# A change to a kernel

A Trainium2 kernel in raw Bass. Each change is traced through the code before it is run; then its result is given, and at the end why.

## The inputs

From the reference program:

~~~python
D_MODEL = 2048
BATCH = 1
SEQ = 256
DEPTH = 1
HEAD_DIM = 128
N_HEADS = 4
BRANCH_WIDTH = N_HEADS * HEAD_DIM
N_BRANCHES = 4
DIFF_DIM = HEAD_DIM // 2
IDX_HEADS = 16
IDX_DIM = 64
TOPK_MAX = 256
DILATED_CONFIGS = ((128, 1), (512, 4), (2048, 16))
N_BUCKETS = 32
MAX_DISTANCE = 2048
BLOCK_Q = 128
RMS_EPS = 1e-6
N_BIAS_HEADS = 3 * N_HEADS
QKV_COLS = 3 * BRANCH_WIDTH
IN_SIZES = (N_BRANCHES * BRANCH_WIDTH, N_BRANCHES * D_MODEL, QKV_COLS, IDX_HEADS * IDX_DIM,
            IDX_DIM, IDX_HEADS, QKV_COLS, N_HEADS, QKV_COLS, QKV_COLS)
IN_OFFSETS = tuple(int(o) for o in np.cumsum(IN_SIZES)[:-1])
N_IN = int(sum(IN_SIZES))
MIX_WIDTH = D_MODEL
GROUP_WIDTH = MIX_WIDTH // 4
N_HEADS_PER_MIXER = GROUP_WIDTH // HEAD_DIM
CHUNK = 128
SHORT_CONV = 3
CONFORMER_CONV = 31
POOL_WINDOWS = (2, 4, 8, 16)
POOL_GROUP = GROUP_WIDTH // len(POOL_WINDOWS)
D_FF = ((8 * D_MODEL // 3 + 255) // 256) * 256
PLE_DIM = 256
EPS = 1e-6
A_COLS = 2 * GROUP_WIDTH
def setup_inputs(seed=0):
    out = dict(first_inputs(seed))
    for name, value in second_inputs(seed + 1).items():
        if name != "x":
            out[name + "_2"] = value
    return out
def setup_inputs(seed=0):
    import zlib
    import numpy as np
    out = dict(_drawn_inputs(seed))
    spreads = {}
    factors = {'diff_lk1': 5.892,
     'diff_lq2': 6.225,
     'diff_subln_w': 3.534,
     'sgu_ln_g_2': 6.134,
     'sgu_ln_b_2': 33.152,
     'sgu_b_2': 4.474,
     'cf_conv_b_2': 5.005,
     'cf_ln_g_2': 3.726,
     'cf_ln_b_2': 8.0,
     'norm_ple_g_2': 34.9,
     'pool_scale_2': 3.158,
     'norm_ffn_g_2': 3.449}
    for name, (base, spread) in spreads.items():
        noise = np.random.default_rng([zlib.crc32(name.encode()), seed]).standard_normal(out[name].shape)
        drawn = base * np.exp(spread * noise) if base else spread * noise
        out[name] = jnp.asarray(drawn.astype(out[name].dtype))
    for name, factor in factors.items():
        out[name] = (out[name] * factor).astype(out[name].dtype)
    return out
~~~

## The kernel

This version passes the check below. Parts that the changes do not touch are left out, as marked.

~~~python
from contextlib import ExitStack
import numpy as np
import concourse.bass as bass
from concourse import mybir
F32 = mybir.dt.float32
F32R = mybir.dt.float32r
I32 = mybir.dt.int32
ACT = mybir.ActivationFunctionType
ALU = mybir.AluOpType
AX = mybir.AxisListType
NEG = -1.0e30
TAKEN = -3.0e38
EPS = 1e-6
R = 5
H = 4
AHEAD = 3
WARM = 5
CHUNK = 7
UNIT = 2048
GELU = float(0.044715 * np.sqrt(2 / np.pi))
WIDE, NARROW = slice(0, 256), slice(256, 384)
# ... lines 22 to 32 left out
class Group:
    def __init__(self, number, name, kind, W, cols, parts, first):
        self.number, self.name, self.kind, self.W, self.cols, self.parts = number, name, kind, W, cols, parts
        self.first, self.last = first, first + len(parts) - 1
        self.by_act = name[0] in ("narrow", "qi", "v", "q", "gate", "v2", "scc", "proj", "ple")
# ... lines 38 to 40 left out
def plan(A):
    groups, units = [], []
    def group(name, kind, W, cols, parts):
        g = Group(len(groups), name, kind, W, cols, parts, len(units))
        groups.append(g)
# ... lines 46 to 54 stand in the diff
        group(("q", i), "T", w_in, base, K16)
        group(("k", i), "T", w_in, base + 512, K16)
    for f in range(4):
        for b in range(4):
            group(("gate", 4 * f + b), "N", w_in, 2048 + 2048 * b + 512 * f, K16)
            group(("branch", 4 * f + b), "N", A["w_branch"][0, b], 512 * f, [[(k, 4 * b + k) for k in range(4)]])
    for f in range(4):
        group(("out", f), "N", A["w_out"][0], 512 * f, K16)
    for h in range(2):
        group(("cf", h), "T", w_in2, (2560 + 256 * h, 3072 + 256 * h), K16)
    group(("v2", 0), "N", w_in2, 512, K16)
    for name, col in (("u2", 0), ("zd", 3584), ("scc", 2048), ("sch", 1024), ("bg", 1536)):
        group((name, 0), "T", w_in2, col, K16)
    for f in range(4):
        group(("out2", f), "N", A["w_out_2"][0], 512 * f, [K16[q] for q in MIX_ORDER])
    def down(js, turn):
        for f in range(4):
            group(("down", 4 * turn + f), "N", A["w_down_2"][0], 512 * f,
                  [[(4 * j + k, 4 * (j % 4) + k) for k in range(4)] for j in js])
    for j in range(11):
        group(("fg", j), "N", A["w_gate_2"][0], 512 * j, K16)
        if j in (4, 8):
            down(range(j - 4, j), j // 4 - 1)
        group(("fu", j), "N", A["w_up_2"][0], 512 * j, K16)
    for f in range(4):
        group(("proj", f), "N", A["w_ple_proj_2"][0], 512 * f, [[(0, 0), (1, 1)]])
    down((8, 9, 10), 2)
    for f in range(4):
        group(("ple", f), "N", A["w_ple_gate_2"][0], 512 * f, K16)
# ... lines 84 to 88 left out
def build_hybrid(nc, A, C, out, scratch):
    with ExitStack() as ctx:
        def sem(name):
            return ctx.enter_context(nc.semaphore(name))
        def sb(name, shape, dt=F32, where=None):
            return (where or ctx).enter_context(nc.sbuf_tensor(name, shape, dt))
        hi = [sb(f"hi{i}", [128, UNIT], F32R) for i in range(H)]
        raw, lo = [], []
        for i in range(R):
            with ExitStack() as here:
                raw.append(sb(f"raw{i}", [128, UNIT], F32, here))
            lo.append(sb(f"lo{i}", [128, UNIT], F32R))
        XH = sb("XH", [128, 16, 256], F32R)
        XL = sb("XL", [128, 16, 256], F32R)
        YH = sb("YH", [128, 16, 256], F32R)
        YL = sb("YL", [128, 16, 256], F32R)
        ID = sb("ID", [128, 128])
# ... lines 106 to 116 left out
        with ExitStack() as p1:
            X0 = sb("X0", [128, 2, 2048], F32, p1)
# ... lines 119 to 185 left out
        psA = ctx.enter_context(nc.psum_tensor("psA", [128, 2, 1024], F32))
        psB = ctx.enter_context(nc.psum_tensor("psB", [128, 2, 1024], F32))
# ... lines 188 to 191 left out
        quads = [c4(x) for x in (psA[:, 0, :], psA[:, 1, :], psB[:, 0, :], psB[:, 1, :])]
        SPREAD = psB[:, 1, 0:64].rearrange("p (t c) -> p t c", t=2)
        FB, ssp, NW, rx, w0 = small(4), small(4), small(16), small(2), small(2)
# ... lines 195 to 201 left out
        r1, sr, v2, w2_, rr_, hr2, r2h, hr3, r5 = [small(2) for _ in range(9)]
        gm, gv, gy, gw = small(8), small(8), small(8), small(8)
        FC = small(64)
        WI2 = WI.rearrange("p (t c) -> p t c", t=2)
# ... lines 206 to 211 stand in the diff
        id_landed, vr_landed, rb_landed, oh_landed, fc_landed = [sem(n + "_landed") for n in ("id", "vr", "rb", "oh", "fc")]
        rb_filled, zeros_made, squares_made, rx_made = sem("rb_filled"), sem("zeros_made"), sem("squares_made"), sem("rx_made")
        rd_made, rx_spread, rx_copied, ki_made = sem("rd_made"), sem("rx_spread"), sem("rx_copied"), sem("ki_made")
        nw_turned, nw_made, x_turned, xh_made, xl_made = [sem(n) for n in ("nw_turned", "nw_made", "x_turned", "xh_made", "xl_made")]
        vec_turned, vec_made, sub_made = sem("vec_turned"), sem("vec_made"), sem("sub_made")
        bias_dotted, bias_made, bias_out, bt_landed = [sem(n) for n in ("bias_dotted", "bias_made", "bias_out", "bt_landed")]
        z_tanh = sem("z_tanh")
        spread_done, wi_made, ff_made = sem("spread_done"), sem("wi_made"), sem("ff_made")
        lam_dot, lam_exp = sem("lam_dot"), sem("lam_exp")
        index_dotted, relu_made, index_added = sem("index_dotted"), sem("relu_made"), sem("index_added")
        softlog_made, ls_made, cum_dotted, cq_made = [sem(n) for n in ("softlog_made", "ls_made", "cum_dotted", "cq_made")]
        lsb_made, cum2_dotted, nm_made = sem("lsb_made"), sem("cum2_dotted"), sem("nm_made")
        logits_dotted, logits_read, max_made, exp_made = [sem(n) for n in ("logits_dotted", "logits_read", "max_made", "exp_made")]
        probs_turned, probs_copied, comb_made = sem("probs_turned"), sem("probs_copied"), sem("comb_made")
        values_dotted, heads_read, subsq_made, diff_scaled = [sem(n) for n in ("values_dotted", "heads_read", "subsq_made", "diff_scaled")]
        flip_turned, flip_high, flip_low = sem("flip_turned"), sem("flip_high"), sem("flip_low")
        merged_made, fw_landed = sem("merged_made"), sem("fw_landed")
        xr_landed = [sem(f"xr_landed{i}") for i in range(4)]
        ss1_made, h_made, ss2_made, ss3_made, ss4_made, ss5_made = [sem(n) for n in (
            "ss1_made", "h_made", "ss2_made", "ss3_made", "ss4_made", "ss5_made")]
        srd_made, sb_dotted, sb_made = sem("srd_made"), sem("sb_dotted"), sem("sb_made")
        ln_landed, bs_landed, pw_landed, sw_landed = [sem(n + "_landed") for n in ("ln", "bs", "pw", "sw")]
        sw_turned, sw_made = sem("sw_turned"), sem("sw_made")
        cf_tanh, conv_taps, cm_dotted, cm_made, ca_centered, cv_squared = [sem(n) for n in (
            "cf_tanh", "conv_taps", "cm_dotted", "cm_made", "ca_centered", "cv_squared")]
        var_dotted, ca_normed, cn_tanh, cn_made = [sem(n) for n in ("var_dotted", "ca_normed", "cn_tanh", "cn_made")]
        gelu_sq, gelu_in, gelu_th = sem("gelu_sq"), sem("gelu_in"), sem("gelu_th")
        sgu_mean, sgu_sq, sgu_scale, sgu_norm, sgu_v_made = [sem(n) for n in (
            "sgu_mean", "sgu_sq", "sgu_scale", "sgu_norm", "sgu_v_made")]
        spatial_dotted, sgu_made, pool_ready, pool_dotted = [sem(n) for n in (
            "spatial_dotted", "sgu_made", "pool_ready", "pool_dotted")]
        mix_high, mix_low, short_taps = sem("mix_high"), sem("mix_low"), sem("short_taps")
        ffn_scales, p_landed, p_turned, ph_made, pt_made = [sem(n) for n in (
            "ffn_scales", "p_landed", "p_turned", "ph_made", "pt_made")]
        fg_tanh, ple_scale, ple_tanh, ple_sum, fg_landed = [sem(n) for n in (
            "fg_tanh", "ple_scale", "ple_tanh", "ple_sum", "fg_landed")]
        r5_made, scaled_act, scaled_dve, out_stored = [sem(n) for n in ("r5_made", "scaled_act", "scaled_dve", "out_stored")]
        groups, units = plan(A)
        n_units = len(units)
# ... lines 251 to 257 stand in the diff
        def done(name):
            return named[name].last + 1
# ... lines 260 to 270 stand in the diff
        TURN3 = {347 + 3 * f: f for f in range(4)}
        TURNH = {named[("fu", j)].last + 2: j for j in range(11)}
        TAPS = [(j, c) for j in range(31) for c in range(2)]
        CONV = {177 + 9 * h + i: (h, TAPS[2 + CHUNK * i if i else 0:2 + CHUNK * i + CHUNK]) for h in range(2) for i in range(9)}
# ... lines 275 to 288 left out
        def vec(name):
            return A[name].rearrange("a (r c) -> (a r) c", c=128)
        def cols(f):
            return X[:, :, 512 * f:512 * f + 512]
        def scale_cols(gcol, f):
            return [VC[:, gcol + 4 * f + k:gcol + 4 * f + k + 1] for k in range(4)]
# ... lines 295 to 305 stand in the diff
                places = [(g.cols, 512)] if isinstance(g.cols, int) else [(c, 256) for c in g.cols or ()]
                if g.kind == "narrow":
                    places = [(12800, 80), (14416, 4)]
                width = sum(n for _, n in places)
                dst = raw[slot][:, 0:nk * width].rearrange("p (k n) -> p k n", k=nk)
                if u >= R:
                    e.wait_ge(unit_done, u - R + 1)
                at = 0
                for c, n in places:
                    e.dma_start(dst[:, :, at:at + n], w[:, :, c:c + n]).then_inc(raw_landed[slot], 16)
# ... lines 316 to 320 left out
        def gpsimd_program(e):
            for dst, src in ((VR[0:16, :], vec("norm_w")), (VR[16:32, :], vec("norm_mix_g_2")),
# ... lines 323 to 325 left out
                             (VR[80:81, :], A["diff_subln_w"]),
                             (VR[81:93, :], A["sc_conv_w_2"].rearrange("a j (r c) -> (a j r) c", c=128)),
                             (CR[:, :], A["cf_conv_w_2"].rearrange("a j (r c) -> (a j r) c", c=128)),
# ... lines 329 to 331 left out
            e.dma_start(RB[0:32, :], A["rel_bias"]).then_inc(rb_landed, 16)
            for dst, src in ((OH[0:33, :, :], C["c_oh"]), (CM[:, :], C["c_cm"]), (FB, rows(A["fox_b_f"], 4)),
                             (LQ[:, 0:64], rows(A["diff_lq1"], 64)), (LQ[:, 64:128], rows(A["diff_lk1"], 64)),
                             (LQ[:, 128:192], rows(A["diff_lq2"], 64)), (LQ[:, 192:256], rows(A["diff_lk2"], 64))):
# ... lines 336 to 343 left out
            for f in range(4):
                e.dma_start(cols(f), xv[:, :, 512 * f:512 * f + 512]).then_inc(xr_landed[f], 16)
                if f == 0:
                    e.dma_start(FW[:, :], rows(A["final_norm_w"], 2048)).then_inc(fw_landed, 16)
            e.wait_ge(unit_done, done(("out", 3)))
            e.wait_ge(srd_made, 1)
            e.dma_start(LG[:, 0, :], rows(A["sgu_ln_g_2"], 512)).then_inc(ln_landed, 16)
            e.dma_start(LG[:, 1, :], rows(A["sgu_ln_b_2"], 512)).then_inc(ln_landed, 16)
            e.dma_start(BS[:, :], A["sgu_b_2"].rearrange("a h t -> a (h t)")).then_inc(bs_landed, 16)
            e.dma_start(PW[:, :, :], A["pool_w_2"][0].rearrange("g c d -> c g d")).then_inc(pw_landed, 16)
            e.dma_start(B[:, 1, 0:512].rearrange("p (h s) -> p h s", h=4),
                        A["sgu_w_2"][0].rearrange("h t s -> t h s")).then_inc(sw_landed, 16)
            e.wait_ge(unit_done, done(("out2", 3)))
            e.dma_start(PP[:, :, :], A["p_2"][0, 0].rearrange("(t p) c -> p t c", p=128)).then_inc(p_landed, 16)
            e.wait_ge(unit_done, done(("down", 11)))
            e.dma_start(FG[:, :], rows(A["final_norm_g_2"], 2048)).then_inc(fg_landed, 16)
        def tensor_program(e):
# ... lines 361 to 364 left out
            def operand(name):
# ... lines 366 to 371 left out
                return XH, XL
            def await_operand(g, i):
                name, n = g.name
                if name == "narrow":
                    e.wait_ge(xl_made, 2 * i + 2)
                elif name in ("qi", "z", "v", "q", "k", "gate"):
                    e.wait_ge(xl_made, i + 1)
# ... lines 379 to 392 left out
                else:
                    e.wait_ge(flip_low, THIRD + i + 1)
            def unit(u):
                g, i = units[u]
# ... lines 397 to 403 stand in the diff
                    e.wait_ge(bank_act if before.by_act else bank_dve, before.freed)
# ... lines 405 to 410 stand in the diff
                    elif g.kind == "N":
                        c = slice(512 * j, 512 * j + 512)
                        for t in range(2):
                            s = slice(128 * t, 128 * t + 128)
                            x = three(ps[:, 512 * t:512 * t + 512], (AH[:, kb, s], AL[:, kb, s]), (hh[:, c], ll[:, c]), first, last)
                    else:
                        for c in range(4):
                            s = slice(512 * j + 128 * c, 512 * j + 128 * c + 128)
                            x = three(ps[:, 256 * c:256 * c + 256], (hh[:, s], ll[:, s]), (AH[:, kb, :], AL[:, kb, :]),
                                      first and c % 2 == 0, last)
                x.then_inc(unit_done, 1)
            def flip(src, pair):
                ps = c4(psB[:, pair, :])
                for k in range(4):
# ... lines 425 to 442 stand in the diff
                e.transpose(psB[:, 1, 0:93], VR[:, :], ID[0:93, 0:93])
                e.transpose(psB[:, 1, 512:636], CR[:, :], ID[0:124, 0:124]).then_inc(vec_turned, 1)
            def biases():
                e.wait_ge(rb_landed, 16)
# ... lines 447 to 450 left out
            def spread():
                e.wait_ge(bank_act, freed(("narrow", 0)))
                e.wait_ge(bias_made, 1)
                e.wait_ge(vec_made, 1)
                for t in range(2):
                    e.transpose(SPREAD[:, t, 0:20], KI[64:84, 128 * t:128 * t + 128], ID[64:84, 64:84])
                e.matmul(psB[64:128, 0, 0:256], ID[0:64, 0:64], KI[0:64, :], start=True, stop=True).then_inc(spread_done, 1)
# ... lines 458 to 482 left out
            def attend(b, i):
                h = value_of(b, i)
                if h is not None:
                    n, hs = HEAD0[b] + h, slice(128 * h, 128 * h + 128)
# ... lines 487 to 500 left out
                if turn:
# ... lines 502 to 509 left out
                    for c in range(3):
                        x = e.transpose(PT[:, 128 * c:128 * c + 128], PB[:, src, 128 * c:128 * c + 128], ID[:, :])
# ... lines 512 to 552 left out
                        x = e.matmul(o, ONE[0:1, :], BS[0:1, 128 * h:128 * h + 128], start=False, stop=True)
                x.then_inc(spatial_dotted, 1)
            def channel_sum(dst, src, counted):
                for c in range(4):
# ... lines 557 to 573 stand in the diff
                if u in ATTEND:
                    attend(*ATTEND[u])
                if u in ATTENDED:
                    attended(ATTENDED[u])
# ... lines 578 to 586 left out
                if u == 175:
                    e.wait_ge(sw_landed, 16)
                    e.wait_ge(sb_made, 1)
                    for h in range(4):
                        x = e.transpose(psB[:, 0, 128 * h:128 * h + 128], B[:, 1, 128 * h:128 * h + 128], ID[:, :])
# ... lines 592 to 610 left out
                if u == 221:
# ... lines 612 to 614 left out
                    for k in range(2):
                        for t in range(2):
                            x = e.transpose(ps[:, k, 128 * t:128 * t + 128], PP[:, t, 128 * k:128 * k + 128], ID[:, :])
# ... lines 618 to 624 left out
                    e.wait_ge(bank_dve, freed(("down", 8 + TURN3[u])))
                    turn_h(THIRD + TURN3[u], TURN3[u])
            e.wait_ge(zeros_made, 1)
            for _ in range(WARM):
# ... lines 629 to 635 stand in the diff
                if u == 193:
                    spatial()
        def scalar_program(e):
            steps = [0]
# ... lines 640 to 643 left out
            def split(u):
                g, i = units[u]
                m = 672 if g.kind == "narrow" else 512 * len(g.parts[i])
                e.wait_ge(raw_landed[u % R], landed[u])
# ... lines 648 to 653 stand in the diff
                if isinstance(scale, float):
                    e.activation(dst, ps, ACT.Copy, scale=scale).then_inc(flip_high, 1)
                else:
                    for k in range(4):
                        x = e.activation(dst[:, k, :], ps[:, k, :], ACT.Copy, scale=scale[k])
                    x.then_inc(flip_high, 1)
            def squares(f, src, dst, made):
                fs = slice(512 * f, 512 * f + 512)
# ... lines 662 to 665 left out
            def input_squares(half):
                for t in range(2):
                    n = 2 * half + t
                    e.wait_ge(x_landed[2 * t + half], 16)
                    if n:
# ... lines 671 to 683 stand in the diff
                    hs = slice(128 * h, 128 * h + 128)
                    e.wait_ge(values_dotted, HEAD0[b] + h + 1)
                    if h == 0:
                        e.wait_ge(flip_turned, 2)
                    for t in range(2):
                        ob = OB[:, 128 * t:128 * t + 128]
                        e.activation(YN[:, t, hs], ob, ACT.Copy)
# ... lines 691 to 694 left out
                if turn:
# ... lines 696 to 700 left out
                    e.activation(PS[:, h % 2, :], PT, ACT.Copy).then_inc(probs_copied, 1)
# ... lines 702 to 726 left out
                e.wait_ge(gelu_in, n)
                e.activation(t, t, ACT.Tanh, scale=GELU).then_inc(gelu_th, 1)
            def part_high(src, block, scale):
                e.activation(YH[:, 4 * block:4 * block + 4, :], src, ACT.Copy, scale=scale).then_inc(mix_high, 1)
# ... lines 731 to 753 stand in the diff
                    e.wait_ge(index_dotted, h + 1)
# ... lines 755 to 766 stand in the diff
                    attend(*ATTEND[u])
                if u in ATTENDED:
                    b = ATTENDED[u]
                    if b == 2:
# ... lines 771 to 775 left out
                if u == 172:
                    e.wait_ge(sb_dotted, 1)
                    e.activation(SB[:, :], psB[:, 0, 0:256], ACT.Copy).then_inc(sb_made, 1)
                if u in TURN1:
                    f = TURN1[u]
                    high(FIRST + f, XH[:, 4 * f:4 * f + 4, :], 1, scale_cols(16, f))
                if u in (176, 185):
                    h = (176, 185).index(u)
                    cs = slice(2 * h, 2 * h + 2)
# ... lines 785 to 812 left out
                if u == 196:
                    e.wait_ge(cm_dotted, 1)
                    e.activation(ST[:, 0, :], psB[:, 0, 0:256], ACT.Copy, scale=1.0 / 512).then_inc(cm_made, 1)
                    e.wait_ge(ca_centered, 1)
                    e.activation(CB[:, :, :], CA[:, :, :], ACT.Square).then_inc(cv_squared, 1)
                if u == 197:
                    e.wait_ge(pool_dotted, 1)
                    for g in range(4):
                        x = e.activation(YH[:, 12 + g, :], c4(psB[:, 1, :])[:, g, :], ACT.Copy, scale=VC[:, 76 + g:77 + g])
# ... lines 822 to 831 left out
                if u in TURN2:
                    f = TURN2[u]
                    high(SECOND + f, XH[:, 4 * f:4 * f + 4, :], 1, scale_cols(32, f))
                if u == 221:
                    e.wait_ge(p_turned, 1)
                    e.activation(PH[:, :, :], psB[:, 0, 0:512].rearrange("p (k t) -> p k t", k=2), ACT.Copy).then_inc(ph_made, 1)
# ... lines 838 to 840 left out
                if u in TURN3:
                    f = TURN3[u]
                    high(THIRD + f, XH[:, 4 * f:4 * f + 4, :], 1, scale_cols(48, f))
            def post(g):
                name, n = g.name
                ps = bank(g)
                def take(dst):
                    e.wait_ge(unit_done, g.last + 1)
                    e.activation(dst, ps, ACT.Copy).then_inc(bank_act, 1)
                if name == "narrow":
                    e.wait_ge(unit_done, g.last + 1)
                    e.activation(KI[0:84, :], ps[0:84, 0:256], ACT.Copy).then_inc(bank_act, 1)
# ... lines 853 to 862 left out
                elif name == "v":
# ... lines 864 to 866 left out
                    e.activation(V2[:, n % 2, 0, :], ps[:, 0:512], ACT.Copy, scale=rx[:, 0:1])
                    e.activation(V2[:, n % 2, 1, :], ps[:, 512:1024], ACT.Copy, scale=rx[:, 1:2]).then_inc(bank_act, 1)
# ... lines 869 to 886 left out
                elif name == "v2":
                    e.wait_ge(unit_done, g.last + 1)
                    e.wait_ge(srd_made, 1)
                    e.activation(B[:, 0, 0:512], ps[:, 0:512], ACT.Copy, scale=sr[:, 0:1])
                    e.activation(B[:, 0, 512:1024], ps[:, 512:1024], ACT.Copy, scale=sr[:, 1:2]).then_inc(bank_act, 1)
# ... lines 892 to 910 left out
                elif name == "proj":
                    e.wait_ge(unit_done, g.last + 1)
                    e.activation(PJ[:, :, 512 * n:512 * n + 512], ps.rearrange("p (t n) -> p t n", t=2), ACT.Copy).then_inc(bank_act, 1)
                elif name == "ple":
                    fs = slice(512 * n, 512 * n + 512)
# ... lines 916 to 924 left out
                    finish(e.activation(JK, X[:, 0, fs], ACT.Square, accum_out=ss5[:, n:n + 1]))
                    e.wait_ge(ple_sum, 2 * n + 2)
                    e.activation(JK, X[:, 1, fs], ACT.Square, accum_out=ss5[:, 4 + n:5 + n]).then_inc(ss5_made, 1)
            e.dma_start(ID[:, :], C["c_id"]).then_inc(id_landed, 16)
# ... lines 929 to 944 stand in the diff
                    post(g)
            e.wait_ge(r5_made, 1)
            e.activation(PJ[:, 0, 0:1024], PJ[:, 0, 0:1024], ACT.Copy, scale=r5[:, 0:1]).then_inc(scaled_act, 1)
            e.wait_ge(scaled_act, 1)
            e.dma_start(outv[:, 0, 0:1024], PJ[:, 0, 0:1024]).then_inc(out_stored, 16)
        def vector_program(e):
# ... lines 951 to 972 left out
            def split(u):
                g, i = units[u]
                m = 672 if g.kind == "narrow" else 512 * len(g.parts[i])
                e.wait_ge(hi_made, u + 1)
                e.tensor_tensor(lo[u % R][:, 0:m], raw[u % R][:, 0:m], hi[u % H][:, 0:m].bitcast(F32),
                                ALU.subtract).then_inc(lo_made, 1)
            def low(n, dst, dstH, pair, scale):
                ps, dH = c4(psB[:, pair, :]), dstH.bitcast(F32)
                e.wait_ge(flip_high, n + 1)
                if isinstance(scale, float):
                    e.scalar_tensor_tensor(out=dst, in0=ps, scalar=scale, in1=dH, op0=ALU.mult,
                                           op1=ALU.subtract).then_inc(flip_low, 1)
                else:
                    for k in range(4):
                        x = e.scalar_tensor_tensor(out=dst[:, k, :], in0=ps[:, k, :], scalar=scale[k], in1=dH[:, k, :],
                                                   op0=ALU.mult, op1=ALU.subtract)
                    x.then_inc(flip_low, 1)
            def input_scales():
# ... lines 991 to 994 left out
                for t in range(2):
                    x = e.tensor_scalar(RD[:, 128 * t:128 * t + 128], ID[:, :], rx[:, t:t + 1], None, ALU.mult)
                x.then_inc(rd_made, 1)
                finish(e.tensor_tensor(rw, rx, rx, ALU.mult))
                e.tensor_scalar(rw, rw, 1.0 / 32, None, ALU.mult)
                e.tensor_scalar(rq, rx, 128 ** -0.5, None, ALU.mult)
                e.tensor_scalar(rd, rx, 64 ** -0.5, None, ALU.mult)
# ... lines 1002 to 1015 stand in the diff
                e.wait_ge(oh_landed, 7 * 16)
                e.wait_ge(bias_dotted, 1)
                finish(e.tensor_tensor(w, q4[:, :, 0, :], q4[:, :, 1, :], ALU.mult))
                e.tensor_reduce(s2, w, AX.X, ALU.add).then_inc(lam_dot, 1)
                e.wait_ge(lam_exp, 1)
                finish(e.scalar_tensor_tensor(out=lam, in0=pr[:, 1:2], scalar=-0.2, in1=pr[:, 0:1],
                                              op0=ALU.add, op1=ALU.subtract))
# ... lines 1023 to 1039 left out
            def forget_head(h):
# ... lines 1041 to 1047 left out
                e.scalar_tensor_tensor(out=NM[:, h, 0:256], in0=L[i][:, 0:256], scalar=cq[:, 4 + h:5 + h],
                                       in1=rev(CM[:, :], 255, 256), op0=ALU.subtract, op1=ALU.subtract)
                e.scalar_tensor_tensor(out=NM[:, h, 256:384], in0=L[i][:, 0:128], scalar=cq[:, h:h + 1],
                                       in1=rev(CM[:, :], 127, 128), op0=ALU.subtract, op1=ALU.subtract).then_inc(nm_made, 1)
            def attend(b, i):
                h = value_of(b, i)
                if h is not None and b != 2:
                    hs, z = slice(128 * h, 128 * h + 128), Z2[:, b % 2]
# ... lines 1056 to 1082 left out
                if i < len(jobs(b)):
# ... lines 1084 to 1089 left out
                    if b == 1:
                        e.wait_ge(nm_made, 4)
                        e.scalar_tensor_tensor(out=LB[:, k, WIDE], in0=L[k][:, WIDE], scalar=scale[:, 1:2], in1=NM[:, h, WIDE],
                                               op0=ALU.mult, op1=ALU.subtract)
                        e.scalar_tensor_tensor(out=LB[:, k, NARROW], in0=L[k][:, NARROW], scalar=scale[:, 0:1],
                                               in1=NM[:, h, NARROW], op0=ALU.mult, op1=ALU.subtract).then_inc(logits_read, 1)
# ... lines 1096 to 1107 left out
            def diff_norm():
# ... lines 1109 to 1116 left out
                for t in range(2):
                    for h in range(4):
                        hs = slice(128 * h, 128 * h + 128)
# ... lines 1120 to 1122 left out
            def mix_scales():
# ... lines 1124 to 1134 left out
                for t in range(2):
                    x = e.tensor_scalar(ST[:, 0, 128 * t:128 * t + 128], ID[:, :], sr[:, t:t + 1], None, ALU.mult)
                x.then_inc(srd_made, 1)
            def conv_start(h):
                cs = slice(2 * h, 2 * h + 2)
# ... lines 1140 to 1159 left out
            def part_low(src, block, scale, n):
                e.wait_ge(mix_high, n)
                e.scalar_tensor_tensor(out=YL[:, 4 * block:4 * block + 4, :], in0=src, scalar=scale,
                                       in1=YH[:, 4 * block:4 * block + 4, :].bitcast(F32), op0=ALU.mult,
                                       op1=ALU.subtract).then_inc(mix_low, 1)
# ... lines 1165 to 1170 left out
            def pool_means():
# ... lines 1172 to 1176 left out
                for g, (S, n) in enumerate(((P1, 2), (P2, 4), (P1, 8), (P2, 16))):
                    finish(e.tensor_tensor(S[:, g, 16:32], S[:, g, 16:32], FC[:, 16 * g:16 * g + 16], ALU.mult))
                    x = e.scalar_tensor_tensor(out=w4[:, g, :], in0=S[:, g, 16:272], scalar=1.0 / n, in1=PA[:, g, 16:272],
                                               op0=ALU.mult, op1=ALU.subtract)
                x.then_inc(pool_ready, 1)
# ... lines 1182 to 1192 stand in the diff
                        x = e.scalar_tensor_tensor(out=FF[:, 4 * t:4 * t + 4], in0=SPREAD[:, t, 16:20], scalar=rx[:, t:t + 1],
                                                   in1=FB, op0=ALU.mult, op1=ALU.add)
# ... lines 1195 to 1216 stand in the diff
                    attend(*ATTEND[u])
                if u == 70:
                    diff_norm()
                if u in ATTENDED:
                    b = ATTENDED[u]
                    bs = slice(4 * b, 4 * b + 4)
# ... lines 1223 to 1232 left out
                if u in TURN1:
                    f = TURN1[u]
                    low(FIRST + f, XL[:, 4 * f:4 * f + 4, :], XH[:, 4 * f:4 * f + 4, :], 1, scale_cols(16, f))
# ... lines 1236 to 1271 left out
                if u == 196:
                    e.wait_ge(cm_made, 1)
                    e.tensor_tensor(CA[:, :, :], CA[:, :, :], over(ST[:, 0, :], 4), ALU.subtract).then_inc(ca_centered, 1)
                if u == 197:
                    e.wait_ge(mix_high, 2)
                    for g in range(4):
                        x = e.scalar_tensor_tensor(out=YL[:, 12 + g, :], in0=c4(psB[:, 1, :])[:, g, :], scalar=VC[:, 76 + g:77 + g],
                                                   in1=YH[:, 12 + g, :].bitcast(F32), op0=ALU.mult, op1=ALU.subtract)
# ... lines 1280 to 1308 left out
                if u in TURN2:
                    f = TURN2[u]
                    low(SECOND + f, XL[:, 4 * f:4 * f + 4, :], XH[:, 4 * f:4 * f + 4, :], 1, scale_cols(32, f))
# ... lines 1312 to 1318 left out
                if u == 221:
                    e.wait_ge(ph_made, 1)
                    e.tensor_tensor(PL[:, :, :], psB[:, 0, 0:512].rearrange("p (k t) -> p k t", k=2), PH[:, :, :].bitcast(F32),
                                    ALU.subtract).then_inc(pt_made, 1)
                if u in TURNH:
                    j = TURNH[u]
                    js = slice(4 * (j % 4), 4 * (j % 4) + 4)
                    low(HIDDEN + j, YL[:, js, :], YH[:, js, :], 1, 1.0)
                if u in TURN3:
                    f = TURN3[u]
                    low(THIRD + f, XL[:, 4 * f:4 * f + 4, :], XH[:, 4 * f:4 * f + 4, :], 1, scale_cols(48, f))
# ... lines 1330 to 1335 left out
            def post(g):
# ... lines 1337 to 1361 left out
                elif name == "out":
                    e.wait_ge(unit_done, g.last + 1)
                    e.wait_ge(xr_landed[n], 16)
                    e.tensor_tensor(cols(n), cols(n), ps.rearrange("p (t n) -> p t n", t=2), ALU.add).then_inc(bank_dve, 1)
                    e.wait_ge(ss1_made, n + 1)
                    e.wait_ge(fw_landed, 16)
                    e.tensor_tensor(cols(n), cols(n), over(FW[:, 512 * n:512 * n + 512], 2), ALU.mult).then_inc(h_made, 1)
                elif name == "cf":
                    cs = slice(2 * n, 2 * n + 2)
# ... lines 1371 to 1395 left out
                elif name == "out2":
                    e.wait_ge(unit_done, g.last + 1)
                    for t in range(2):
                        c = slice(512 * n, 512 * n + 512)
# ... lines 1400 to 1415 left out
                elif name == "down":
# ... lines 1417 to 1419 left out
                    e.tensor_tensor(cols(f), cols(f), ps.rearrange("p (t n) -> p t n", t=2), ALU.add).then_inc(bank_dve, 1)
                elif name == "ple":
                    fs = slice(512 * n, 512 * n + 512)
# ... lines 1423 to 1430 left out
                                               op1=ALU.add).then_inc(ple_sum, 1)
                    e.wait_ge(ple_sum, 2 * n + 2)
                    e.wait_ge(fg_landed, 16)
                    finish(e.tensor_tensor(PJ[:, :, fs], cols(n), over(FG[:, fs], 2), ALU.mult))
# ... lines 1435 to 1447 stand in the diff
                    post(g)
            e.wait_ge(ss5_made, 4)
            row_sums(ss5, v2)
            mean_eps(v2, 2048)
# ... lines 1452 to 1470 left out
def _constants():
# ... lines 1472 to 1477 left out
    for n in range(384):
        if d[n] < 0 or d[n] > 255:
            oh[32, :, n] = NEG
            continue
# ... lines 1482 to 1495 left out
_INS = ["x", "norm_w", "w_in", "fox_b_f", "diff_lq1", "diff_lk1", "diff_lq2", "diff_lk2", "diff_subln_w", "w_branch",
# ... lines 1497 to 1500 left out
def kernel(**inputs):
# ... lines 1502 to 1507 left out
    for name in _INS:
        a = _np.ascontiguousarray(inputs[name])
        arrays[f"in_{name}_dram"] = a
        ins[name] = nc.dram_tensor(f"in_{name}_dram", a.shape, _mybir.dt.from_np(a.dtype), kind="ExternalInput").ap()
    for name, a in _constants().items():
        arrays[f"in_{name}_dram"] = a
        consts[name] = nc.dram_tensor(f"in_{name}_dram", a.shape, _mybir.dt.float32, kind="ExternalInput").ap()
    out = nc.dram_tensor("out_0_dram", (1, 256, 2048), _mybir.dt.float32, kind="ExternalOutput").ap()
    scratch = nc.dram_tensor("scratch_dram", (12, 384), _mybir.dt.float32, kind="Internal").ap()
# ... lines 1517 to 1519 left out
~~~

## The check

Each version is built for the chip and then run in the instruction-level simulator with its race detector on. The run must end, and the outputs must be finite and agree with the reference within bounds. A version can fail by a data race, a semaphore race, a deadlock, NaN or inf, wrong values, a read of memory that it has not written, or a refusal by the build. The simulator fills memory that was never written with NaN and refuses most reads of bytes that still belong to an earlier tile.

## Change 1, to the kernel above

~~~diff
--- before.py
+++ after.py
@@ -46,9 +46,9 @@
         for i in range(len(parts)):
             units.append((g, i))
     w_in, w_in2 = A["w_in"][0], A["w_in_2"][0]
-    group(("narrow", 0), "narrow", w_in, None, [[(8 * q + k, 8 * q + k) for k in range(8)] for q in range(2)])
     group(("qi", 0), "T", w_in, 11776, K16)
     group(("qi", 1), "T", w_in, 12288, K16)
+    group(("narrow", 0), "narrow", w_in, None, [[(8 * q + k, 8 * q + k) for k in range(8)] for q in range(2)])
     for i, base in enumerate((10240, 12880, 14420, 15956)):
         group(("z", i), "N", w_in, 512 * i, K16)
         group(("v", i), "N", w_in, base + 1024, K16)
@@ -206,6 +206,7 @@
         ls2 = ls.rearrange("p (t c) -> p t c", t=2)
         raw_landed = [sem(f"raw_landed{i}") for i in range(R)]
         hi_made, lo_made, unit_done = sem("hi_made"), sem("lo_made"), sem("unit_done")
+        first_high, first_low = sem("first_high"), sem("first_low")
         bank_act, bank_dve = sem("bank_act"), sem("bank_dve")
         act_step, dve_step = sem("act_step"), sem("dve_step")
         x_landed = [sem(f"x_landed{i}") for i in range(4)]
@@ -251,7 +252,7 @@
         named = {g.name: g for g in groups}
         landed, total_landed = [], [0] * R
         for u, (g, _) in enumerate(units):
-            total_landed[u % R] += 32 if g.kind == "narrow" or not isinstance(g.cols, (int, type(None))) else 16
+            total_landed[u % R] += 64 if u == 0 else 32 if g.kind == "narrow" or not isinstance(g.cols, (int, type(None))) else 16
             landed.append(total_landed[u % R])
         def freed(name):
             return named[name].freed
@@ -260,11 +261,11 @@
         def bank(g):
             return psA[:, g.number % 2, :]
         MERGED, FIRST, SECOND, HIDDEN, THIRD = 4, 8, 12, 16, 27
-        HEADS = {11 + n: (2 * n, 2 * n + 1) for n in range(8)}
-        TOPK = {20 + n: (2 * n, 2 * n + 1) for n in range(4)}
-        FORGET = {26 + h: h for h in range(4)}
-        ATTEND = {s + i: (b, i) for b, s, n in ((0, 31, 6), (1, 43, 6), (2, 59, 11), (3, 75, 6)) for i in range(n)}
-        ATTENDED = {37: 0, 49: 1, 71: 2, 81: 3}
+        HEADS = {12 + n: (2 * n, 2 * n + 1) for n in range(8)}
+        TOPK = {21 + n: (2 * n, 2 * n + 1) for n in range(4)}
+        FORGET = {27 + h: h for h in range(4)}
+        ATTEND = {s + i: (b, i) for b, s, n in ((0, 32, 6), (1, 43, 6), (2, 59, 11), (3, 75, 6)) for i in range(n)}
+        ATTENDED = {38: 0, 49: 1, 71: 2, 81: 3}
         MERGE = {95 + 20 * f: f for f in range(4)}
         TURN1 = {160 + 4 * f: f for f in range(4)}
         TURN2 = {208 + 4 * f: f for f in range(4)}
@@ -295,11 +296,19 @@
         outv = out[0].rearrange("(t p) n -> p t n", p=128)
         xv = A["x"][0].rearrange("(t p) n -> p t n", p=128)
         def sync_program(e):
-            for c in range(2):
+            def input_half(c):
                 for t in range(2):
                     s = slice(1024 * c, 1024 * c + 1024)
                     e.dma_start(X0[:, t, s], A["x"][0, 128 * t:128 * t + 128, s]).then_inc(x_landed[2 * t + c], 16)
+            input_half(0)
+            w = A["w_in"][0].rearrange("(k p) n -> p k n", p=128)
+            for k in range(4):
+                e.dma_start(raw[0][:, 512 * k:512 * k + 512], w[:, k, 11776:12288]).then_inc(raw_landed[0], 16)
             for u, (g, i) in enumerate(units):
+                if u == 0:
+                    continue
+                if u == 2:
+                    input_half(1)
                 slot, part = u % R, g.parts[i]
                 k0, nk = part[0][0], len(part)
                 w = g.W.rearrange("(k p) n -> p k n", p=128)[:, k0:k0 + nk, :]
@@ -397,7 +406,8 @@
                 hh, ll, ps = hi[u % H], lo[u % R], bank(g)
                 AH, AL = operand(g.name[0])
                 part = g.parts[i]
-                e.wait_ge(lo_made, u + 1)
+                if u:
+                    e.wait_ge(lo_made, u + 1)
                 await_operand(g, i)
                 if i == 0 and g.number >= 2:
                     before = groups[g.number - 2]
@@ -405,6 +415,10 @@
                 for j, (_, kb) in enumerate(part):
                     first = i == 0 and j == 0
                     last = i == len(g.parts) - 1 and j == len(part) - 1
+                    if u == 0 and j < 3:
+                        e.wait_ge(first_low, j + 1)
+                    elif u == 0:
+                        e.wait_ge(lo_made, 1)
                     if g.kind == "narrow":
                         c = slice(84 * j, 84 * j + 84)
                         x = three(ps[0:84, 0:256], (hh[:, c], ll[:, c]), (AH[:, kb, :], AL[:, kb, :]), first, last)
@@ -425,18 +439,17 @@
                     for t in range(2):
                         x = e.transpose(ps[:, k, 128 * t:128 * t + 128], src(t, k), ID[:, :])
                 x.then_inc(flip_turned, 1)
-            def turn_x():
-                for half in range(2):
-                    for t in range(2):
-                        e.wait_ge(x_landed[2 * t + half], 16)
-                        for f in (2 * half, 2 * half + 1):
-                            if f == 3 and t == 0:
-                                e.wait_ge(nw_made, 1)
-                            for k in range(4):
-                                c = 512 * f + 128 * k
-                                x = e.transpose(quads[f][:, k, 128 * t:128 * t + 128], X0[:, t, c:c + 128], ID[:, :])
-                            if t == 1:
-                                x.then_inc(x_turned, 1)
+            def turn_x(half):
+                for t in range(2):
+                    e.wait_ge(x_landed[2 * t + half], 16)
+                    for f in (2 * half, 2 * half + 1):
+                        if f == 3 and t == 0:
+                            e.wait_ge(nw_made, 1)
+                        for k in range(4):
+                            c = 512 * f + 128 * k
+                            x = e.transpose(quads[f][:, k, 128 * t:128 * t + 128], X0[:, t, c:c + 128], ID[:, :])
+                        if t == 1:
+                            x.then_inc(x_turned, 1)
             def vectors():
                 e.wait_ge(vr_landed, 12 * 16)
                 e.wait_ge(xl_made, 4)
@@ -557,17 +570,20 @@
                     x = e.matmul(dst, ONE, src[:, c, :], start=c == 0, stop=c == 3)
                 x.then_inc(counted, 1)
             def side(u):
-                if u == 2:
+                if u == 1:
+                    turn_x(1)
+                if u == 6:
                     vectors()
                     e.wait_ge(rd_made, 1)
                     e.wait_ge(xl_made, 3)
                     e.matmul(psB[:, 0, 0:256], ONE, RD[:, :], start=True, stop=True).then_inc(rx_spread, 1)
-                if u == 3:
+                if u == 7:
                     biases()
+                if u == 11:
                     spread()
                 for h in HEADS.get(u, ()):
                     index_head(h)
-                if u == 25:
+                if u == 26:
                     forget_sums()
                 if u in FORGET:
                     forget_head(FORGET[u])
@@ -629,7 +645,7 @@
                 e.matmul(psA[:, 0, 0:256], QI[:, 0, 0:128], QI[:, 0, :], start=True, stop=True)
             e.wait_ge(id_landed, 32)
             e.transpose(psB[:, 1, 1008:1024], VN[:, :], ID[0:16, 0:16]).then_inc(nw_turned, 1)
-            turn_x()
+            turn_x(0)
             for u in range(n_units):
                 side(u)
                 unit(u)
@@ -648,6 +664,11 @@
                 if u >= H:
                     e.wait_ge(unit_done, u - H + 1)
                 e.activation(hi[u % H][:, 0:m], raw[u % R][:, 0:m], ACT.Copy).then_inc(hi_made, 1)
+            def first_split():
+                for k in range(4):
+                    s = slice(512 * k, 512 * k + 512)
+                    e.wait_ge(raw_landed[0], 16 * k + 16)
+                    e.activation(hi[0][:, s], raw[0][:, s], ACT.Copy).then_inc(first_high if k < 3 else hi_made, 1)
             def high(n, dst, pair, scale):
                 ps = c4(psB[:, pair, :])
                 e.wait_ge(flip_turned, n + 1)
@@ -671,13 +692,12 @@
                         e.wait_ge(squares_made, n)
                     e.activation(flat(YN[:, :, :]), X0[:, t, 1024 * half:1024 * half + 1024], ACT.Square,
                                  accum_out=ssp[:, 2 * t + half:2 * t + half + 1]).then_inc(squares_made, 1)
-            def turn_x(half):
-                for f in (2 * half, 2 * half + 1):
-                    e.wait_ge(x_turned, f + 1)
-                    for k in range(4):
-                        c = 4 * f + k
-                        x = e.activation(XH[:, c, :], quads[f][:, k, :], ACT.Copy, scale=NW[:, c:c + 1])
-                    x.then_inc(xh_made, 1)
+            def turn_x(f):
+                e.wait_ge(x_turned, f + 1)
+                for k in range(4):
+                    c = 4 * f + k
+                    x = e.activation(XH[:, c, :], quads[f][:, k, :], ACT.Copy, scale=NW[:, c:c + 1])
+                x.then_inc(xh_made, 1)
             def attend(b, i):
                 h = value_of(b, i)
                 if h is not None and b == 2:
@@ -731,23 +751,29 @@
             def side(u):
                 z8, t8 = [B[:, n, :].rearrange("p (g d) -> p g d", g=8) for n in (0, 1)]
                 if u == 1:
-                    input_squares(1)
-                if u == 2:
+                    turn_x(2)
+                    split(2)
+                    turn_x(3)
+                    split(3)
+                if u in (2, 3):
+                    input_squares(u - 2)
+                if u == 6:
                     e.wait_ge(vec_turned, 1)
                     e.activation(VC[:, :], psB[:, 1, 0:93], ACT.Copy)
                     e.activation(CW[:, :], psB[:, 1, 512:636], ACT.Copy, scale=0.5).then_inc(vec_made, 1)
                     e.wait_ge(rx_spread, 1)
                     e.activation(RX[:, :], psB[:, 0, 0:256], ACT.Copy).then_inc(rx_copied, 1)
-                if u == 3:
+                if u == 7:
                     e.wait_ge(bias_dotted, 1)
                     e.activation(G[0:8, 0, :], psB[0:8, 0, 0:384], ACT.Copy)
                     e.activation(G[0:4, 1, :], psB[0:4, 0, 512:896], ACT.Copy).then_inc(bias_made, 1)
+                if u == 11:
                     e.wait_ge(spread_done, 1)
                     e.activation(KI[64:128, :], psB[64:128, 0, 0:256], ACT.Copy)
                     e.wait_ge(rx_made, 1)
                     e.activation(WI2[:, 0, :], SPREAD[:, 0, 0:16], ACT.Copy, scale=rw[:, 0:1])
                     e.activation(WI2[:, 1, :], SPREAD[:, 1, 0:16], ACT.Copy, scale=rw[:, 1:2]).then_inc(wi_made, 1)
-                if u == 4:
+                if u == 8:
                     e.wait_ge(lam_dot, 1)
                     e.activation(pr, s2, ACT.Exp).then_inc(lam_exp, 1)
                 for h in HEADS.get(u, ()):
@@ -755,12 +781,12 @@
                     if h >= 2:
                         e.wait_ge(index_added, h - 1)
                     e.activation(PS[:, h % 2, :], L[h % 2], ACT.Relu).then_inc(relu_made, 1)
-                if u == 24:
+                if u == 25:
                     e.wait_ge(ff_made, 1)
                     finish(e.activation(ex, FF, ACT.Abs))
                     finish(e.activation(ex, ex, ACT.Exp, scale=-1.0))
                     e.activation(ex, ex, ACT.Ln, bias=1.0).then_inc(softlog_made, 1)
-                if u == 25:
+                if u == 26:
                     e.wait_ge(cum_dotted, 1)
                     e.activation(cq, OB[:, 0:8], ACT.Copy).then_inc(cq_made, 1)
                 if u in ATTEND:
@@ -929,16 +955,14 @@
             e.dma_start(VN[:, :], vec("norm_w")).then_inc(id_landed, 16)
             e.wait_ge(nw_turned, 1)
             e.activation(NW, psB[:, 1, 1008:1024], ACT.Copy).then_inc(nw_made, 1)
-            input_squares(0)
             e.wait_ge(nw_made, 1)
             turn_x(0)
-            split(0)
+            first_split()
             turn_x(1)
             split(1)
-            split(2)
             for u in range(n_units):
                 side(u)
-                if u + AHEAD < n_units:
+                if 0 < u < n_units - AHEAD:
                     split(u + AHEAD)
                 g, i = units[u]
                 if u == g.last:
@@ -1002,14 +1026,22 @@
                 e.tensor_copy(rback[:, 0:1], rx[:, 1:2])
                 e.tensor_copy(rback[:, 1:2], rx[:, 0:1])
                 e.tensor_scalar(rh, rx, 0.5, None, ALU.mult).then_inc(rx_made, 1)
-            def turn_x(half):
-                for f in (2 * half, 2 * half + 1):
-                    e.wait_ge(xh_made, f + 1)
-                    for k in range(4):
-                        c = 4 * f + k
-                        x = e.scalar_tensor_tensor(out=XL[:, c, :], in0=quads[f][:, k, :], scalar=NW[:, c:c + 1],
-                                                   in1=XH[:, c, :].bitcast(F32), op0=ALU.mult, op1=ALU.subtract)
-                    x.then_inc(xl_made, 1)
+            def first_split():
+                for k in range(4):
+                    s = slice(512 * k, 512 * k + 512)
+                    if k < 3:
+                        e.wait_ge(first_high, k + 1)
+                    else:
+                        e.wait_ge(hi_made, 1)
+                    e.tensor_tensor(lo[0][:, s], raw[0][:, s], hi[0][:, s].bitcast(F32),
+                                    ALU.subtract).then_inc(first_low if k < 3 else lo_made, 1)
+            def turn_x(f):
+                e.wait_ge(xh_made, f + 1)
+                for k in range(4):
+                    c = 4 * f + k
+                    x = e.scalar_tensor_tensor(out=XL[:, c, :], in0=quads[f][:, k, :], scalar=NW[:, c:c + 1],
+                                               in1=XH[:, c, :].bitcast(F32), op0=ALU.mult, op1=ALU.subtract)
+                x.then_inc(xl_made, 1)
             def lambda_dots():
                 q4 = LQ.rearrange("p (c x d) -> p c x d", c=2, x=2)
                 w = LB[:, 0, 0:128].rearrange("p (c d) -> p c d", c=2)
@@ -1182,11 +1214,16 @@
             def side(u):
                 z2 = B[:, 0, :].rearrange("p (t n) -> p t n", t=2)
                 if u == 1:
+                    turn_x(2)
+                    split(2)
+                    turn_x(3)
+                    split(3)
+                if u == 4:
                     input_scales()
-                if u == 2:
+                if u == 6:
                     e.wait_ge(vec_made, 1)
                     e.tensor_scalar(SUB, VC[:, 80:81], 0.4, None, ALU.mult).then_inc(sub_made, 1)
-                if u == 3:
+                if u == 11:
                     e.wait_ge(wi_made, 1)
                     e.wait_ge(oh_landed, 7 * 16)
                     for t in range(2):
@@ -1195,22 +1232,22 @@
                     x.then_inc(ff_made, 1)
                     e.wait_ge(rx_copied, 1)
                     e.tensor_tensor(KI[:, :], KI[:, :], RX[:, :], ALU.mult).then_inc(ki_made, 1)
-                if u == 4:
+                if u == 8:
                     lambda_dots()
                 for h in HEADS.get(u, ()):
                     index_head(h)
-                if u == 19:
+                if u == 20:
                     e.wait_ge(index_added, 16)
                     finish(e.tensor_tensor(SC[:, WIDE], SC[:, WIDE], rev(CM[:, :], 255, 256), ALU.add))
                     finish(e.tensor_tensor(SC[:, NARROW], SC[:, NARROW], rev(CM[:, :], 127, 128), ALU.add))
                 for _ in TOPK.get(u, ()):
                     take_best()
-                if u == 24:
+                if u == 25:
                     finish(e.tensor_scalar(SC[:, :], SC[:, :], -2.0e38, NEG, ALU.is_gt, ALU.mult))
                     e.wait_ge(softlog_made, 1)
                     e.scalar_tensor_tensor(out=ls, in0=FF, scalar=0.0, in1=ex, op0=ALU.min, op1=ALU.subtract).then_inc(ls_made, 1)
                 if u in FORGET:
-                    if u == 26:
+                    if u == 27:
                         e.wait_ge(ls_made, 1)
                     forget_head(FORGET[u])
                 if u in ATTEND:
@@ -1435,13 +1472,12 @@
             e.memset(RB[:, :], 1.0).then_inc(rb_filled, 1)
             e.memset(QI[:, 0:4, :], 0.0).then_inc(zeros_made, 1)
             turn_x(0)
-            split(0)
+            first_split()
             turn_x(1)
             split(1)
-            split(2)
             for u in range(n_units):
                 side(u)
-                if u + AHEAD < n_units:
+                if 0 < u < n_units - AHEAD:
                     split(u + AHEAD)
                 g, i = units[u]
                 if u == g.last:
~~~

### Trace

1. The hunks, in order.
   - `plan`: the narrow group moves behind qi 0 and qi 1. Units 0-3 are qi 0, 4-7 qi 1, 8-9 narrow, 10-13 z 0.
   - New semaphores `first_high` and `first_low`.
   - `landed`: unit 0 counts 64 on `raw_landed[0]`.
   - `HEADS`, `TOPK`, `FORGET` and the first `ATTEND` run shift by one unit.
   - Sync queue: input half 0, then four DMAs into `raw[0]`, unit 1, input half 1, unit 2 onward.
   - TensorE: unit 0 waits per piece; `turn_x(half)` is divided, half 1 in `side(1)`; vectors, biases and spread go to 6, 7 and 11.
   - ScalarE: `first_split`; `turn_x(f)`; squares at 2 and 3; other sides shift.
   - VectorE: the same `first_split` and shifts, with `input_scales` at 4.

2. The order of splits is counted first. Both engines do the first split and `split(1)` before the loop, `split(2)` and `split(3)` in `side(1)`, and then the loop skips u=0 and does `split(4)` at u=1. A middle trip, u=100, does 103; the last, u=n_units-4, does n_units-1. Every unit is split once and in order, so `hi_made` and `lo_made` equal u+1 after unit u. That count closes.

3. Does the staged start deadlock? TensorE runs `turn_x(0)`, then unit 0, which needs `xl_made` 1 and the first splits. `side(1)` then turns half 1, whose DMAs are issued before unit 2 with no wait. Unit 1 needs `xl_made` 2, which comes before the loop on VectorE. ScalarE in `side(1)` waits `x_turned` 3 and 4, raised by TensorE's `side(1)`; `split(4)` waits `unit_done` 1, already behind TensorE. VectorE waits `xh_made` 3 and 4. No edge goes back, so this part closes.

4. PSUM at the start. Group 0 uses `psA[:, 0, :]`, which is `quads[0]`. Unit 0 waits `xl_made` 1, raised after VectorE has read that quad, and VectorE waited for ScalarE's read through `xh_made`. Group 1 uses `psA[:, 1, :]` from unit 4; unit 3 (i=3) had waited `xl_made` 4. Half 1 goes to psB, and quad 3 waits `nw_made`, which closes the NW read of `psB[:, 1, 1008:1024]`. Narrow is group 2, in psA 0 again, and waits the bank count of qi 0. No collision appears here.

5. The normalisation chain. `input_squares(0)` and `(1)` at ScalarE's u=2 and 3 give `squares_made` 4 before ScalarE reaches u=4. VectorE's `input_scales` at 4 raises `rd_made`; TensorE waits for it at 6, and ScalarE's `rx_spread` wait is at 6. ScalarE's post of qi 0 at u=3 stands before that; it needs unit 3, which does not depend on the squares. The printed `rw` is rx squared over 32 and is applied to WI, which accounts for the unscaled qi. The deciding lines of the qi post are left out. No cycle shows.

6. The narrow consumers. KI is written by ScalarE's post at u=9; `spread()` at 11 waits `freed(("narrow", 0))`, `bias_made` (u=7) and `vec_made` (u=6). ScalarE's `side(11)` waits `spread_done`, and VectorE's waits `wi_made`, so both read SPREAD after it is written. `ki_made` follows in VectorE's `side(11)`, and the first index heads are at 12. `lam_dot` and `lam_exp` are both at u=8, behind `vec_made`. These orders hold.

7. The shifted tables: heads 12-19, mask at 20, best picks 21-24, `SC` finish at 25, forget 27-30, branch 0 at 32-37 and 38. Branch 1 still starts at 43. The k 0 group ends at unit 25, before 32. The runs do not overlap; this closes on the printed numbers.

8. Unit 0's consumers. TensorE waits `first_low` 1, 2, 3 and then `lo_made` 1. VectorE waits `first_high` 1, 2, 3 and then `hi_made` 1. Each of these semaphores is raised by one engine in its instruction order, one per piece, so a value names one piece. These are sound, provided the raw pieces are there.

9. The raw pieces: who guarantees them? The writer is
   `e.dma_start(raw[0][:, 512 * k:512 * k + 512], ...).then_inc(raw_landed[0], 16)`
   for k=0..3, with no wait between the four. The reader is
   `e.wait_ge(raw_landed[0], 16 * k + 16)`
   followed by an ACT copy of `raw[0][:, s]`. Each DMA moves 128 partitions by 2 KiB, and its 16 increments come from up to 16 SDMA engines that finish independently. The Trainium skill, on DMA, states that two DMAs in flight on one semaphore can let a wait for 16·(k+1) pass before DMA k has fully landed, because the later DMA's early completions fill the count. It asks for one semaphore per in-flight slot.

10. Run with numbers: at k=0 the wait is for 16. Suppose 12 engines have finished piece 0 and four of them have also finished piece 1. The count is 16 while four engines' share of piece 0 has not landed. ScalarE then reads columns 0-511 of those partitions too early. The same holds at 32 and 48. Does the common sync queue order them? The same page states that completion is not FIFO per issuing engine. Does the last wait, at 64, repair it? It covers piece 3 only after all 64 increments, but pieces 0-2 have been copied to `hi[0]` by then. Nothing else stands between the DMAs and the copies: `x_turned` 1, waited before, concerns X0 only.

11. How do the other lines use shared DMA counts? `id_landed` is waited at 32 for its two DMAs, `oh_landed` at 7·16, and `vr_landed` at 12·16: full totals. The narrow unit's two DMAs give 32, and `split` waits the total. X0 keeps four semaphores, `x_landed[0..3]`, and `xr_landed` is a list too. So the partial wait on a count that several DMAs in flight raise is new with this change.

12. Reuse of slot 0: unit 5's DMA waits `unit_done` 1, so its 16 comes after the 64 has been consumed, and its split waits 80. No further fault lies there.

13. Weighing: splits, banks and the moved chains close. The waits at 16, 32 and 48 can be met by increments of different DMAs, whatever the schedule of the engines. A checker that tracks which increments can satisfy a wait should object at the first of them, before any value is compared; the stale read of `raw[0]` is the same fault seen from the memory side. The forecast is a semaphore race on `raw_landed[0]`, with some chance of a pass if the four DMAs on one queue are treated as ordered.

Verdict before the run: it fails with a semaphore race (chance of passing: 14 in 100).

### Result

The version failed with a semaphore race.

~~~text
SemaphoreRace: Activation (I-824) waits for semaphore $100 raw_landed0 >= 16, which can be met by SP (I-54) (incremented it to 16) and also by SP (I-57) (incremented it to 64): on hardware the wait may pass after either.
~~~

## Trying a fix

Steps 9 and 10 found it: Activation's wait for `raw_landed0` >= 16 admits increments of SP I-54 and of SP I-57, whose completion makes 64. Each piece needs its own count; leaving the fourth on `raw_landed[0]` restores unit 0's usual 16 and keeps the staging.

~~~diff
--- before.py
+++ after.py
@@ -208,4 +208,5 @@
         hi_made, lo_made, unit_done = sem("hi_made"), sem("lo_made"), sem("unit_done")
         first_high, first_low = sem("first_high"), sem("first_low")
+        first_landed = [sem(f"first_landed{i}") for i in range(3)] + [raw_landed[0]]
         bank_act, bank_dve = sem("bank_act"), sem("bank_dve")
         act_step, dve_step = sem("act_step"), sem("dve_step")
@@ -253,5 +254,5 @@
         landed, total_landed = [], [0] * R
         for u, (g, _) in enumerate(units):
-            total_landed[u % R] += 64 if u == 0 else 32 if g.kind == "narrow" or not isinstance(g.cols, (int, type(None))) else 16
+            total_landed[u % R] += 32 if g.kind == "narrow" or not isinstance(g.cols, (int, type(None))) else 16
             landed.append(total_landed[u % R])
         def freed(name):
@@ -304,5 +305,5 @@
             w = A["w_in"][0].rearrange("(k p) n -> p k n", p=128)
             for k in range(4):
-                e.dma_start(raw[0][:, 512 * k:512 * k + 512], w[:, k, 11776:12288]).then_inc(raw_landed[0], 16)
+                e.dma_start(raw[0][:, 512 * k:512 * k + 512], w[:, k, 11776:12288]).then_inc(first_landed[k], 16)
             for u, (g, i) in enumerate(units):
                 if u == 0:
@@ -668,5 +669,5 @@
                 for k in range(4):
                     s = slice(512 * k, 512 * k + 512)
-                    e.wait_ge(raw_landed[0], 16 * k + 16)
+                    e.wait_ge(first_landed[k], 16)
                     e.activation(hi[0][:, s], raw[0][:, s], ACT.Copy).then_inc(first_high if k < 3 else hi_made, 1)
             def high(n, dst, pair, scale):
~~~

Each wait for 16 is now met by one DMA alone. Unit 5's DMA on `raw_landed[0]` comes after `unit_done` 1, hence after the fourth piece's wait, and its split waits for 32, matching the restored total. Three semaphores are added; roughly 135 are visible, below the 256 on the core, of which some are reserved. The remaining risk is a race the first message hid, most likely where X0, now read until the squares at units 2 and 3, shares space with a later tile. Chance of passing: 77 in 100.

The patched version passed the check.

The run confirms that separate counts remove the race and that no further fault shows in the moved chains; the patched version was not run on a chip. It cures the fault: 16 is the whole total of each of `first_landed[0]` to `first_landed[2]`, and unit 5's DMA can add to `raw_landed[0]` only after the fourth piece has been consumed. It adds no wait: each of the four waits now orders its copy after its own piece. The feared reuse of X0's space did not show.

## Why change 1 failed

The Trainium skill's DMA page gives the rule: a DMA's 16 increments come from up to 16 engines that finish independently, and two DMAs in flight on one semaphore can fill a wait before the first has landed. Before the change `split(0)` waited for `landed[0]`, the full total of unit 0's DMAs.

A chip could be harmed: ScalarE could copy columns of `raw[0]` that have not landed.

The trace in hindsight. The forecast was right. Steps 9 and 10 decided it and hold.

Step 7's "The k 0 group ends at unit 25" recounts correctly: q 0 is 18-21 and k 0 is 22-25.

The result settles step 13's doubt whether one queue orders the four DMAs for the checker: it does not. That the moved sides and shifted tables hold is supported by the patched version, which keeps them and passes. Step 5 rested on left-out lines of the qi post.

To carry over. When one load is cut into several DMAs consumed piece by piece, check that no partial wait is on a semaphore that other DMAs in flight also increment; while the pieces are in flight together, the full total, or one semaphore per piece, identifies what landed.
